# A change to a kernel

A Trainium2 kernel in raw Bass. Each change is traced through the code before it is run; then its result is given, and at the end why.

## The inputs

From the reference program:

~~~python
D_MODEL = 1024
BATCH = 1
SEQ = 256
DEPTH = 2
N_A_LAYERS = DEPTH // 2
N_B_LAYERS = DEPTH - N_A_LAYERS
CONV_WIDTH = 31
DIFF_HEADS = 8
DIFF_HEAD_DIM = 64
DIFF_V_DIM = 2 * DIFF_HEAD_DIM
ROT_DIM = DIFF_HEAD_DIM // 4
ROPE_THETA = 500000.0
Q_BLOCK = 128
MEM_TOKENS = 256
MEM_HEADS = 4
MEM_HEAD_DIM = D_MODEL // MEM_HEADS
FFN_HIDDEN = -(-(8 * D_MODEL) // (3 * 256)) * 256
RMS_EPS = 1e-6
LN_EPS = 1e-5
SUBLN_EPS = 1e-5
DEPTH_2 = 1
HEAD_DIM = 64
N_HEADS = D_MODEL // HEAD_DIM
NSA_HEADS = N_HEADS // 2
SWA_HEADS = N_HEADS - NSA_HEADS
NSA_KV = 2
NSA_GROUP = NSA_HEADS // NSA_KV
SWA_KV = 2
SWA_GROUP = SWA_HEADS // SWA_KV
MIX_WIDTH = (NSA_HEADS + SWA_HEADS) * HEAD_DIM
SWA_WINDOW = 128
NSA_WINDOW = 512
CMP_LEN = 32
CMP_STRIDE = 16
CMP_HIDDEN = 256
SLC_BLOCK = 64
SLC_TOPK = 16
NSA_BRANCHES = 3
BAND_QBLOCK = 128
SLC_QCHUNK = 64
D_FF = 2816
CONV_WIDTH_2 = 3
ROPE_THETA_2 = 10000.0
NEG = -1e30
BIG = 1e9
IN_WIDTH = int(sum(IN_SIZES))
def setup_inputs(seed=0):
    out = dict(first_inputs(seed))
    for name, value in second_inputs(seed + 1).items():
        if name != "x":
            out[name + "_2"] = value
    return out
def setup_inputs(seed=0):
    import zlib
    import numpy as np
    out = dict(_drawn_inputs(seed))
    spreads = {}
    factors = {'norm_mix': 3.047,
     'norm_mem': 8.0,
     'conv_b_pw1': 4.466,
     'conv_ln_b': 3.877,
     'kv_norm': 3.374,
     'diff_lambda_q1': 3.781,
     'diff_lambda_k1': 5.542,
     'diff_lambda_q2': 2.847,
     'diff_lambda_k2': 5.1,
     'diff_subln_g': 3.686,
     'swa_sinks_2': 4.062,
     'conv_b_2': 3.345}
    for name, (base, spread) in spreads.items():
        noise = np.random.default_rng([zlib.crc32(name.encode()), seed]).standard_normal(out[name].shape)
        drawn = base * np.exp(spread * noise) if base else spread * noise
        out[name] = __import__('jax').numpy.asarray(drawn.astype(out[name].dtype))
    for name, factor in factors.items():
        out[name] = (out[name] * factor).astype(out[name].dtype)
    return out
~~~

## The kernel

This version passes the check below. Parts that the changes do not touch are left out, as marked.

~~~python
import concourse.bass as bass
from concourse import mybir
from contextlib import ExitStack, contextmanager
import math
import numpy as np
F32 = mybir.dt.float32
F32R = mybir.dt.float32r
BF16 = mybir.dt.bfloat16
I32 = mybir.dt.int32
U32 = mybir.dt.uint32
ALU = mybir.AluOpType
ACT = mybir.ActivationFunctionType
AX_X = mybir.AxisListType.X
P = 128
D = 1024
S = 256
NT = S // P
DC = D // P
# ... lines 19 to 37 left out
RMS_EPS, LN_EPS, SUBLN_EPS = 1e-6, 1e-5, 1e-5
# ... lines 39 to 48 left out
T0, G0 = {}, {}
# ... lines 50 to 71 left out
        self.eng, self.sem, self.base, self.k, self.i, self.per = eng, sem, 0, 0, None, 0
    def link(self, ins):
        self.wait(self.mark(ins))
        return ins
    def mark(self, ins):
        ins.then_inc(self.sem, 1)
        self.k += 1
        return self.k
    def wait(self, k):
        at = self.base + k
        self.eng.wait_ge(self.sem, at if self.i is None else self.i * self.per + at)
    @contextmanager
    def loop(self, n, per, start=0):
        self.base += self.k
        self.k = 0
        if n - start == 1:
            yield start
            assert self.k == per, (self.k, per)
            self.base += per
        else:
            with self.eng.Fori(start, n) as i:
                self.i, self.per = i, per
                self.base -= start * per
                yield i
                assert self.k == per, (self.k, per)
                self.i = None
            self.base += n * per
        self.k = 0
@contextmanager
def loop(eng, n, start=0):
    if n - start == 1:
        yield start
    else:
        with eng.Fori(start, n) as i:
            yield i
class Steps:
    def __init__(self, sem, steps):
        self.sem, self.first, self.n = sem, {}, dict(steps)
        total = 0
        for name, n in steps:
            self.first[name] = total
            total += n
    def at(self, name, k=None):
        return self.first[name] + (self.n[name] if k is None else k)
def build(nc, weights, consts, x_in, mem_in, positions, out):
    ctx = ExitStack()
    with ctx:
        def sb(name, shape, dt=F32, where=ctx):
            return where.enter_context(nc.sbuf_tensor(name, shape, dt))
        def sem(name):
            return ctx.enter_context(nc.semaphore(name))
# ... lines 123 to 125 left out
        X = sb("X", [P, DC, S])
        SQ = sb("SQ", [P, DC, S])
# ... lines 128 to 131 left out
        cst = sb("cst", [P, NCONST])
        R = sb("R", [P, S])
        TG, TU = sb("TG", [P, 2, S + 2]), sb("TU", [P, 2, S + 2])
        SG = sb("SG", [P, 2, S])
# ... lines 136 to 145 stand in the diff
        gates = sb("gates", [P, NT, 24])
        HCm = sb("HCm", [P, 2, 2, 32])
        KCm, VCm = sb("KCm", [P, 16]), sb("VCm", [16, P])
        ident_b, causal_b, band_b = (sb(n, [P, P], BF16) for n in ("ident_b", "causal_b", "band_b"))
# ... lines 150 to 152 left out
        A = sb("A", [P, FC, S])
        Af = A[:, :, :].rearrange("p c s -> p (c s)")
        U = Af[:, 0:DC * (S + CONV - 1)].rearrange("p (c s) -> p c s", c=DC)
        UC = A[:, 10:18, :]
        FHf = FH[:, :, :].rearrange("p c s -> p (c s)")
        Ohi, Olo = FH[:, 0:8, :], FH[:, 8:16, :]
        V2 = Af[:, 16 * S:20 * S].rearrange("p (t n) -> p t n", t=NT)
# ... lines 160 to 164 left out
        acc = [ctx.enter_context(nc.psum_tensor(f"acc{j}", [P, 2, S], F32)) for j in range(2)]
        sc = ctx.enter_context(nc.psum_tensor("sc", [P, 4, 2 * S], F32))
        tp = ctx.enter_context(nc.psum_tensor("tp", [P, 2 * S], F32))
        st = ctx.enter_context(nc.psum_tensor("st", [P, 2 * S], F32))
        raw_loaded = [sem(f"raw_loaded{j}") for j in range(2)]
        cst_loaded, x_loaded, mem_loaded, pos_loaded = (sem(n) for n in ("cst_loaded", "x_loaded", "mem_loaded", "pos_loaded"))
# ... lines 171 to 177 stand in the diff
        consts_ready, conv_done, hid_ready, cmp_mm, cmp_ready = (sem(n) for n in ("consts_ready", "conv_done", "hid_ready", "cmp_mm", "cmp_ready"))
# ... lines 179 to 191 stand in the diff
                        ("z", 2), ("outn", 4), ("post", 4), ("up2", 11)])
# ... lines 193 to 198 stand in the diff
        ROTS = {"diffk": 4, "diffq": 4, "win": 7}
        ROT_SLOT = {"diffk": 8, "diffq": 0, "win": 0}
        KC_SLOT, Q_SLOT, KS_SLOT, KW_SLOT, KSW_SLOT, VC_SLOT = 0, 2, 10, 11, 12, 14
        def C(name, a=0, n=None):
            c0, width = C0[name]
            return cst[:, c0 + a:c0 + a + (width - a if n is None else n)]
        def mem_units(layer):
            units = []
            for h in range(MEM_HEADS):
                kv = 2 * DC + 8 * layer + 2 * h
# ... lines 209 to 327 left out
        def _(pe):
# ... lines 329 to 363 left out
            def stage(name, xhi, xlo, turned=False, source=None, norm_name=None, rotated=None):
                start = 0
                if source is not None:
# ... lines 367 to 369 left out
                    if h.n[source] == 4:
# ... lines 371 to 374 left out
                        for m in range(2):
                            mm = columns(0, xhi, xlo, m, range(6, KC), first=False, last=m == 1)
                    else:
                        pe.wait_ge(s_h, h.at(source))
                        for m in range(2):
                            mm = columns(0, xhi, xlo, m)
                    mm.then_inc(tile_done, 1)
                    if norm_name:
                        pe.wait_ge(s_sq, sq.at(SQ_OF[norm_name]))
                        norm_stats(norm_name)
# ... lines 385 to 392 stand in the diff
                for begin, end in ((start, NTILES[name] // 2),) if rotated is None else ((0, 1), (1, 2)):
                  with loop(pe, end, begin) as i:
                    for j in range(2):
                        tile_in(2 * i + (T0[name] + j))
                        pe.wait_ge(acc_free, 2 * i + (G0[name] + j + 1))
                        for m in range(2):
                            mm = columns(j, xhi, xlo, m, turned=turned)
# ... lines 400 to 404 left out
            def down(name, source):
                def group(i, g, follow=False):
                    pe.wait_ge(acc_free, 2 * i + (G0[name] + g + 1))
                    for part in range(3):
# ... lines 409 to 411 left out
                        for some in (ks[:4], ks[4:]):
                            if follow:
                                pe.wait_ge(s_h, h.at(source, some[-1] // 2 + 1))
                            for m in range(2):
                                for k in some:
                                    o = slice(m * P, (m + 1) * P)
                                    mm = three(acc[g][:, m, :], whi[j][:, k - 8 * part, o], wlo[j][:, k - 8 * part, o],
                                               FH[:, k, :], FL[:, k, :], m == k == 0, m == 1 and k == FC - 1)
                        mm.then_inc(tile_done, 1)
                group(0, 0, follow=True)
# ... lines 422 to 445 stand in the diff
                    if s in steps:
                        steps[s]()
                    if s < len(units):
# ... lines 449 to 451 left out
                        for m, (products, masks) in enumerate(u["S"]):
                            dst = sc[:, 2 * (n % 2) + m, :]
                            for k, (q, key) in enumerate(products):
                                mm = pe.matmul(dst[:, 0:u["keys"]], q, key, start=k == 0,
                                               stop=k == len(products) - 1 and not masks)
                            for k, (mask, c0, w) in enumerate(masks):
                                mm = pe.matmul(dst[:, c0:c0 + w], ident_b[:, :], mask if w < P else mask[:, :],
                                               start=False, stop=k == len(masks) - 1)
                        mm.then_inc(s_done, 1)
                    if 2 <= s < len(units) + 2:
# ... lines 462 to 465 left out
                        for m, c0, w, to in u["T"]:
                            mm = pe.transpose(tp[0:w, to:to + P], E[:, n % 3, m, c0:c0 + w], ident)
                        mm.then_inc(t_done, 1)
                    if s >= 3:
# ... lines 470 to 473 left out
                        for (rows, c0, w), v, (kn, p0, pw), first, last in u["PV"]:
                            dst = acc[g % 2][:, :, :].rearrange("p a b -> p (a b)")
                            mm = pe.matmul(dst[rows, c0:c0 + w], v, PT[0:kn, n % 2, p0:p0 + pw], start=first, stop=last)
# ... lines 477 to 481 left out
            wait_h("mem")
            stage("memk", H2hi, H2lo)
            def value_tile(k):
                tile_in(T0["memv"] + k)
                pe.wait_ge(acc_free, G0["memv"] + k + 1)
# ... lines 487 to 509 stand in the diff
                stage(f"memq{layer}", Hhi, Hlo, source=before, norm_name=f"mem{layer}")
                pe.wait_ge(acc_free, G0[f"attn_mem{layer}"] + 2)
                attention(f"attn_mem{layer}")
                stage(f"memo{layer}", Ohi, Olo, source=f"attn_mem{layer}")
                stage(f"gu{layer}", Hhi, Hlo, source=f"memo{layer}", norm_name=f"ffn{layer}")
                down(f"down{layer}", f"gu{layer}")
                if layer == 1:
# ... lines 517 to 522 stand in the diff
                attention("attn_diff")
                pe.wait_ge(s_sq, sq.at("attn_diff"))
                stats("sub", [(2 * hd + tt, [SQ[:, hd, :]], tt) for hd in range(DIFF_HEADS) for tt in range(NT)])
# ... lines 526 to 534 stand in the diff
                pe.wait_ge(acc_free, G0["cmp"] + kv + 1)
                for part in range(2):
                    tile_in(T0["cmp"] + 2 * kv + part)
                    for m in range(2):
                        for k in range(KC):
                            o = slice(m * P, (m + 1) * P)
                            z = [FHf[:, (2 * kv + l) * 480 + (8 * part + k) * 30:][:, 0:30] for l in range(2)]
                            mm = three(acc[kv][:, m, 0:30], whi[part][:, k, o], wlo[part][:, k, o], z[0], z[1],
                                       part == m == k == 0, part == m == 1 and k == KC - 1)
# ... lines 544 to 550 stand in the diff
                                  HCm[:, 0, m, hd * NCMP:(hd + 1) * NCMP], start=m == 0, stop=m == 1)
                for hd in range(2):
                    for m in range(2):
                        mm = pe.matmul(st[0:NCMP, P + 64 * hd:P + 64 * hd + 64], HCm[:, 1, m, hd * NCMP:(hd + 1) * NCMP],
                                       C("cmp_w2", 128 + 64 * m, 64), start=m == 0, stop=m == 1)
                mm.then_inc(cmp_mm, 1)
            pe.wait_ge(rot_used, ROT0["win"] + ROTS["win"])
            attention("attn_nsa", {4: compressed, 10: lambda: pe.wait_ge(cmp_ready, 1)})
            pe.wait_ge(s_sq, sq.at("attn_nsa"))
# ... lines 560 to 571 stand in the diff
            def split(load, j, done=None):
                act.wait_ge(raw_loaded[j], load)
# ... lines 574 to 577 left out
            def ahead(name, i, per, k, last=False):
                if not last:
                    t = T0[name] + k
                    split(16 * (per // 2) * i + 16 * (t // 2 + 2), k % 2, per * i + (t + 1))
# ... lines 582 to 589 left out
            def pair(t, c):
                return t[:, bass.ds(c, 2), :] if not isinstance(c, int) else t[:, c:c + 2, :]
# ... lines 592 to 689 left out
            def conv_products(i, base, b):
# ... lines 691 to 696 left out
                for k in range(CONV_ACT[b]):
# ... lines 698 to 701 left out
                    else:
                        src = U[:, bass.ds(c, 1), tap:tap + S].rearrange("p o s -> p (o s)")
# ... lines 704 to 719 left out
            with loop(act, 4) as i:
                for j in range(2):
                    ahead("memk", i, 2, j)
                    act.activation(pair(MKV, 4 * i + 2 * j), acc[j][:, :, :], ACT.Copy).then_inc(acc_free, 1)
                    conv_products(i, 3, j)
            def value_tile(k):
                ahead("memv", 0, 8, k)
                act.activation(pair(MKV, 2 * DC + 2 * k), acc[k % 2][:, :, :], ACT.Copy).then_inc(acc_free, 1)
            for k in (0, 1):
# ... lines 729 to 746 stand in the diff
                attention(f"attn_mem{layer}")
                residual(f"memo{layer}", 2, [(Hhi, f"g_ffn{layer}")])
                ffn(f"gu{layer}", ACT.Silu)
                if layer == 1:
# ... lines 751 to 756 left out
                for p in range(4):
                    act.wait_ge(s_given, given.at("sub", p + 1))
                    act.activation(Ohi[:, 2 * p:2 * p + 2, :], A[:, 2 * p:2 * p + 2, :], ACT.Copy,
                                   scale=gsub[:, 0:1]).then_inc(s_taken, 1)
# ... lines 761 to 788 left out
        def _(dve):
            ch = Chain(dve, dve_chain)
            link = ch.link
# ... lines 792 to 796 left out
            def ahead(name, i, per, k, last=False):
                if not last:
                    lower(k % 2, 2 * per * i + 2 * (T0[name] + k + 3))
            def tile(name, i, per, k):
                dve.wait_ge(tile_done, per * i + (T0[name] + k + 1))
            def col(name, c):
                return cst[:, bass.ds(c + C0[name][0], 1)] if not isinstance(c, int) else C(name, c, 1)
            def pair(t, c):
                return t[:, bass.ds(c, 2), :] if not isinstance(c, int) else t[:, c:c + 2, :]
            def both(ap):
                return ap.unsqueeze(1).broadcast_to((P, 2, S))
            def out_acc(ins):
                ins.then_inc(acc_free, 1)
            def lo_scaled(dst, src, hi, name, c):
                for k in range(2):
# ... lines 812 to 838 stand in the diff
                        for g in range(2):
                            def weights(ks):
# ... lines 841 to 867 left out
            def first_turn(eng_loop, norm_name):
                return ((0, 1), (1, eng_loop)) if norm_name and eng_loop > 1 else ((0, eng_loop),)
            def evacuate(name, i, j, ins, norm_name, more=None):
# ... lines 871 to 877 stand in the diff
                else:
                    out_acc(ins())
# ... lines 880 to 884 left out
            def rotate(before, name, i, j):
# ... lines 886 to 893 left out
                link(dve.tensor_tensor(out=turned, in0=sc[:, r % 2, :].rearrange("p (a b) -> p a b", a=2), in1=both(sin), op=ALU.mult))
                link(dve.tensor_tensor(out=q, in0=q, in1=both(cos), op=ALU.mult))
                dve.tensor_tensor(out=q, in0=q, in1=turned, op=ALU.add).then_inc(rot_used, 1)
# ... lines 897 to 903 stand in the diff
                                rotate(name, name, i, j)
                            elif before and j == 0:
                                rotate(before, name, i, j)
            def hidden_rest(name, i, src):
                dve.wait_ge(s_taken, 2 * i + taken.at(name, 2))
                dve.tensor_tensor(out=pair(FL, 2 * i), in0=src, in1=f(pair(FH, 2 * i)), op=ALU.subtract).then_inc(s_h, 1)
            def ffn(name, norm_name):
# ... lines 911 to 924 left out
            def short_conv(dst, src, c):
                before = [None, None]
                for tap in range(3):
                    for k in range(2):
# ... lines 929 to 932 left out
                        else:
                            ch.wait(before[k])
                            ins = dve.scalar_tensor_tensor(out=dst[:, k, :], in0=s_, scalar=w, in1=dst[:, k, :],
                                                           op0=ALU.mult, op1=ALU.add)
                        if tap < 2 or k == 0:
                            before[k] = ch.mark(ins)
                return ins
# ... lines 940 to 946 stand in the diff
                        def up_conv():
                            dve.wait_ge(acc_free, 2 * i + (G0[name] + 4))
                            ch.link(short_conv(up, TU, 4 * i + 2))
                        evacuate(name, i, 0, times_r(TG[:, :, 2:2 + S], 0), norm_name, gate_conv)
                        if start:
                            dve.wait_ge(s_given, 2 * i + given.at(name, 0))
# ... lines 953 to 956 left out
                        for k in range(2):
                            ins = dve.scalar_tensor_tensor(out=up[:, k, :], in0=up[:, k, :], scalar=col("cb2", 4 * i + (2 + k)),
# ... lines 959 to 962 left out
            def attention(name, steps={}):
                units, u0 = ATTN[name], U0[name]
                for s in range(len(units) + 6):
# ... lines 966 to 974 left out
                            link(dve.scalar_tensor_tensor(out=mx[:, r, :], in0=mx[:, r, :], scalar=u["scale"], in1=sinks,
                                                          op0=ALU.mult, op1=ALU.max))
# ... lines 977 to 979 left out
                            dve.tensor_scalar(nb[:, r, :], mx[:, r, :], -u["scale"], None, op0=ALU.mult).then_inc(nb_ready, 1)
                    if 1 <= s <= len(units):
# ... lines 982 to 1002 left out
                        if kind == "diff":
                            link(ins)
                            ins = dve.scalar_tensor_tensor(out=e[0], in0=e[1], scalar=rr[:, 1:2], in1=e[0],
# ... lines 1006 to 1031 left out
            dve.tensor_copy(ident_b[:, :], C("ident"))
# ... lines 1033 to 1066 left out
            def conv_chunk(i, base, between):
# ... lines 1068 to 1071 left out
                dst, before = [at(UC), dve_sum], [None, None]
                for tap in range(CONV - sum(CONV_ACT)):
# ... lines 1074 to 1082 left out
                    else:
                        ch.wait(before[k])
                        ins = dve.scalar_tensor_tensor(out=dst[k], in0=taps(tap), scalar=w, in1=dst[k], op0=ALU.mult, op1=ALU.add)
                    before[k] = ch.mark(ins)
                ch.wait(before[0])
                ch.link(dve.tensor_tensor(out=dst[0], in0=dst[0], in1=dst[1], op=ALU.add))
                dve.wait_ge(conv_share, i + (base + 2))
# ... lines 1090 to 1098 stand in the diff
                        dve.wait_ge(acc_free, 2 * i + (G0["pw1"] + 4))
                        dve.wait_ge(s_taken, i + taken.at("pw1", 1))
                        for k in range(2):
                            dve.scalar_tensor_tensor(out=U[:, bass.ds(2 * i + k, 1), CONV - 1:CONV - 1 + S].rearrange("p o s -> p (o s)"),
                                                     in0=TG[:, k, 2:2 + S], scalar=col("b_pw1", 4 * i + k), in1=SG[:, k, :],
                                                     op0=ALU.add, op1=ALU.mult).then_inc(u_ready, 1)
# ... lines 1105 to 1108 left out
                    else:
                        second_tile()
                        gated()
# ... lines 1112 to 1146 stand in the diff
                                rotate(before, name, i, j)
# ... lines 1148 to 1170 stand in the diff
                    dve.tensor_tensor(out=q, in0=sc[:, p, :].rearrange("p (a b) -> p a b", a=2), in1=q, op=ALU.mult).then_inc(s_given, 1)
                for p in range(4):
                    dve.wait_ge(s_taken, taken.at("sub", p + 1))
# ... lines 1174 to 1180 stand in the diff
                for p in range(4):
                    dve.wait_ge(s_taken, taken.at(name, p + 1))
                    lo_scaled(pair(dst, 2 * p), pair(src, 2 * p), pair(hi, 2 * p), gain, 2 * p).then_inc(s_h, 1)
            norm("final")
            for c in range(DC):
                ins = dve.scalar_tensor_tensor(out=X[:, c, :], in0=X[:, c, :], scalar=C("g_final", c, 1), in1=R[:, :],
                                               op0=ALU.mult, op1=ALU.mult)
# ... lines 1188 to 1194 stand in the diff
                if kv:
                    dve.wait_ge(s_h, h.at("z", kv))
                    dve.wait_ge(acc_free, G0["win"] + 8 + 2)
                z = ZT.rearrange("p (j h c) -> p j h c", j=16, h=2)
                for hd in range(2):
                    for half in range(2):
                        rows = slice(64 * half, 64 * half + 64)
                        for jh in range(2):
                            at = (slot0 + hd) * S + half + 16 * jh
                            src = Af[rows, at:at + 16 * NCMP].rearrange("p (c j two) -> p j c two", j=8, two=2)[:, :, :, 0]
# ... lines 1205 to 1213 stand in the diff
                dve.wait_ge(s_given, given.at("z", kv + 1))
                dve.wait_ge(s_taken, taken.at("z", kv + 1))
                dve.tensor_tensor(out=FHf[:, (2 * kv + 1) * 480:(2 * kv + 2) * 480], in0=ZT,
                                  in1=f(FHf[:, 2 * kv * 480:(2 * kv + 1) * 480]), op=ALU.subtract).then_inc(s_h, 1)
# ... lines 1218 to 1222 left out
            def compressed():
                dve.wait_ge(cmp_mm, 1)
                dve.tensor_copy(KCm[:, 0:NCMP], st[:, 0:NCMP])
# ... lines 1226 to 1233 stand in the diff
                o = pair(A, Q_SLOT + 2 * p)
# ... lines 1235 to 1241 stand in the diff
                for c in range(DC):
                    link(dve.scalar_tensor_tensor(out=M2[:, c, :], in0=M2[:, c, :], scalar=C(gain, c, 1), in1=R[:, :],
                                                  op0=ALU.mult, op1=ALU.mult))
                    if c % 2:
                        dve.tensor_tensor(out=pair(X, c - 1), in0=pair(X, c - 1), in1=pair(M2, c - 1), op=ALU.add).then_inc(done, 1)
            add_normed("g_post2", s_given)
# ... lines 1248 to 1254 stand in the diff
            add_normed("g_fpost2", x_final)
def column_tile(w, cols, k0=0):
    part = w[k0:k0 + KC * P][:, cols]
# ... lines 1258 to 1276 left out
        for layer in range(2):
            plain(w[name][layer])
    plain(w["conv_w_pw2"][0])
    for layer in range(2):
# ... lines 1281 to 1291 left out
    win = w["w_in_2"][0]
    at = np.cumsum([0, 512, 128, 128, 128, 128, 128, 128, 24, 512, 128, 128])
    q_n, k_c, v_c, k_s, v_s, k_w, v_w, g_n, q_w, k_sw, v_sw = (int(a) for a in at[:-1])
    pairs = [hd for c in range(4) for hd in (c, 4 + c)]
    both = lambda c: column_tile(win, rng(c, 64) * 2 + rng(c + 64, 64) * 2)
# ... lines 1297 to 1306 left out
    for kv in range(2):
# ... lines 1308 to 1358 left out
    for tt in range(NT):
# ... lines 1360 to 1384 left out
~~~

## The check

Each version is built for the chip and then run in the instruction-level simulator with its race detector on. The run must end, and the outputs must be finite and agree with the reference within bounds. A version can fail by a data race, a semaphore race, a deadlock, NaN or inf, wrong values, a read of memory that it has not written, or a refusal by the build. The simulator fills memory that was never written with NaN and refuses most reads of bytes that still belong to an earlier tile. The race detector takes semaphore waits and drains, with what follows from them, as order. Queue order serves between TensorE's matmuls and transposes, except in the row-tile case below; on another engine it does not order a compute instruction's write after an earlier compute instruction's read, whatever the distance. It also counts as data races, when nothing orders them, two engines on one PSUM bank and 32-partition quadrant, reads included; two matmuls from different row tiles of one tiling mode into one bank and quadrant; and two Pool instructions in which different Q7 cores both read or both write the same 16 partitions, the cores being counted from each operand's start partition. A wait on an engine's compute instruction covers its earlier compute instructions. Most reads of SBUF or PSUM bytes last written under another tensor's name are refused, padding included.

## Change 1, to the kernel above

~~~diff
--- before.py
+++ after.py
@@ -136,10 +136,10 @@
         E = sb("E", [P, 3, 2, S])
         PT = sb("PT", [P, 2, 2 * S])
         rope_c, rope_s = sb("rope_c", [P, S]), sb("rope_s", [P, S])
-        ones = sb("ones", [P, 1])
-        rt = sb("rt", [P, 15, 16])
-        nw = sb("nw", [P, 4, 16])
-        nwi = sb("nwi", [P, 16], I32)
+        ones = sb("ones", [P, P])
+        rt = sb("rt", [P, 4, 16])
+        nw = sb("nw", [P, 3, S])
+        nwi = sb("nwi", [P, S], I32)
         mx, nb, sm, rs = (sb(n, [P, 2, 2]) for n in ("mx", "nb", "smx", "rs"))
         sk, ske = sb("skm", [P, 2, 2]), sb("ske", [P, 2, 2])
         lam, gsub = sb("lamt", [P, 4]), sb("gsub", [P, 1])
@@ -171,7 +171,8 @@
         hi_out, lo_dve, lo_pool = sem("hi_out"), sem("lo_dve"), sem("lo_pool")
         tile_done, acc_free = sem("tile_done"), sem("acc_free")
         s_given, s_taken, s_sq, s_h = sem("given"), sem("taken"), sem("sq_ready"), sem("h_ready")
-        stat_ready, rt_ready, spread_ready, spread_used = (sem(n) for n in ("stat_ready", "rt_ready", "spread_ready", "spread_used"))
+        stat_ready, rt_ready, spread_ready, st_used = (sem(n) for n in ("stat_ready", "rt_ready", "spread_ready", "st_used"))
+        tokens_ready = sem("tokens_ready")
         s_done, nb_ready, exp_done, p_ready = sem("s_done"), sem("nb_ready"), sem("exp_done"), sem("p_ready")
         t_done, pt_ready, pv_done = sem("t_done"), sem("pt_ready"), sem("pv_done")
         rot_ready, rot_used = sem("rot_ready"), sem("rot_used")
@@ -179,13 +180,13 @@
         x_final, out_done, u_ready = sem("x_final"), sem("out_done"), sem("u_ready")
         prod_ready, prod_used, conv_share = sem("prod_ready"), sem("prod_used"), sem("conv_share")
         dve_chain, act_chain, pool_chain = sem("dve_chain"), sem("act_chain"), sem("pool_chain")
-        given = Steps(s_given, [("lam", 1), ("rope", 1), ("ln_sq", 1), ("ln", 4), ("gu0", 11), ("sub", 4), ("gu1", 11),
+        given = Steps(s_given, [("lam", 1), ("rope", 1), ("ln_sq", 4), ("ln", 4), ("gu0", 11), ("sub", 4), ("gu1", 11),
                                 ("final", 4), ("z", 2), ("outn", 4), ("post", 4), ("up2", 22)])
         taken = Steps(s_taken, [("x0", 1), ("mem", 1), ("lam", 1), ("rope", 1), ("pw1", 4), ("ln", 4), ("pw2", 4),
                                 ("attn_mem0", 4), ("memo0", 4), ("gu0", 22), ("down0", 4), ("sub", 4), ("diffo", 4),
                                 ("attn_mem1", 4), ("memo1", 4), ("gu1", 22), ("final", 4), ("z", 2), ("gates", 1),
                                 ("outn", 4), ("post", 4), ("up2", 22)])
-        sq = Steps(s_sq, [("mix0", 1), ("ln", 1), ("pw2", 4), ("memo0", 4), ("down0", 4), ("attn_diff", 8), ("diffo", 4),
+        sq = Steps(s_sq, [("mix0", 1), ("ln", 4), ("pw2", 4), ("memo0", 4), ("down0", 4), ("attn_diff", 8), ("diffo", 4),
                           ("memo1", 4), ("down1", 4), ("final", 4), ("attn_nsa", 8), ("wout", 4), ("post", 4), ("down2", 4)])
         h = Steps(s_h, [("x0", 1), ("mem", 1), ("ln", 4), ("pw2", 4), ("attn_mem0", 4), ("memo0", 4), ("gu0", 11),
                         ("down0", 4), ("sub", 4), ("diffo", 4), ("attn_mem1", 4), ("memo1", 4), ("gu1", 11), ("final", 4),
@@ -193,6 +194,7 @@
         NORMS = ["mix0", "ln_mu", "ln_var", "mem0", "ffn0", "attn1", "sub", "mem1", "ffn1", "final", "pre2", "out2",
                  "post2", "fpre2", "fpost2"]
         N0 = {name: k for k, name in enumerate(NORMS)}
+        RT = {"sub": 0, "out2": 1, "attn1": 2, "pre2": 3}
         SQ_OF = {"mix0": "mix0", "mem0": "pw2", "ffn0": "memo0", "attn1": "down0", "mem1": "diffo", "ffn1": "memo1",
                  "pre2": "final", "fpre2": "post"}
         ROT0 = {"diffk": 0, "diffq": 4, "win": 8}
@@ -385,8 +387,6 @@
                     tile_in(T0[name] + 1)
                     pe.wait_ge(acc_free, G0[name] + 2)
                     columns(1, xhi, xlo, 0)
-                    if norm_name:
-                        spread(norm_name)
                     columns(1, xhi, xlo, 1).then_inc(tile_done, 1)
                     if name in ROT0:
                         turn_back(name, name, 0, 1)
@@ -422,24 +422,34 @@
                 group(0, 1)
                 for g in range(2):
                     group(1, g)
+            def norm_stats(name, src=SQ, ready=None):
+                if N0[name] > 0:
+                    pe.wait_ge(st_used, N0[name])
+                for k in range(DC):
+                    if ready:
+                        ready(k)
+                    mm = pe.matmul(st[:, 0:S], ones[:, :], src[:, k, :], start=k == 0, stop=k == DC - 1)
+                mm.then_inc(stat_ready, 1)
+            def norm(name, before):
+                norm_stats(name, SQ, lambda k: pe.wait_ge(s_sq, sq.at(before, k // 2 + 1)) if k % 2 == 0 else None)
+            def to_tokens(name):
+                pe.wait_ge(st_used, N0[name] + 1)
+                pe.wait_ge(acc_free, G0[{"attn1": "diffk", "pre2": "win"}[name]] + 3)
+                for tt in range(NT):
+                    mm = pe.matmul(st[:, tt:tt + 1], R[0:1, tt * P:(tt + 1) * P], ones[0:1, 0:1], start=True, stop=True)
+                mm.then_inc(tokens_ready, 1)
             def stats(name, jobs):
-                if N0[name] > 0:
-                    pe.wait_ge(spread_used, N0[name])
+                pe.wait_ge(st_used, N0[name])
                 for col, chunks, tt in jobs:
                     for n, ap in enumerate(chunks):
                         mm = pe.matmul(st[:, col:col + 1], ap[:, tt * P:(tt + 1) * P], ones[:, 0:1],
                                        start=n == 0, stop=n == len(chunks) - 1)
                 mm.then_inc(stat_ready, 1)
-            def spread(name, jobs=None):
-                pe.wait_ge(rt_ready, N0[name] + 1)
-                for col, dst in jobs or [(tt, st[:, tt * P:(tt + 1) * P]) for tt in range(NT)]:
-                    mm = pe.matmul(dst, rt[:, N0[name], col:col + 1].broadcast_to((P, P)), ident, start=True, stop=True)
+            def spread(name, jobs):
+                pe.wait_ge(rt_ready, RT[name] + 1)
+                for col, dst in jobs:
+                    mm = pe.matmul(dst, rt[:, RT[name], col:col + 1].broadcast_to((P, P)), ident, start=True, stop=True)
                 mm.then_inc(spread_ready, 1)
-            def norm_stats(name, src=SQ):
-                stats(name, [(tt, [src[:, k, :] for k in range(DC)], tt) for tt in range(NT)])
-            def norm(name, src=SQ):
-                norm_stats(name, src)
-                spread(name)
             def attention(name, steps={}):
                 units, u0 = ATTN[name], U0[name]
                 for s in range(len(units) + 3):
@@ -487,23 +497,12 @@
                 for m in range(2):
                     mm = columns(k % 2, H2hi, H2lo, m, turned=True)
                 mm.then_inc(tile_done, 1)
-            value_tile(0)
-            value_tile(1)
-            pe.wait_ge(spread_used, N0["ln_mu"])
-            for k in range(DC):
-                pe.wait_ge(conv_done, 1 + k + 1)
-                for tt in range(NT):
-                    mm = pe.matmul(st[:, tt:tt + 1], UC[:, k, tt * P:(tt + 1) * P], ones[:, 0:1],
-                                   start=k == tt == 0, stop=k == DC - 1 and tt == NT - 1)
-            mm.then_inc(stat_ready, 1)
-            value_tile(2)
-            spread("ln_mu")
+            for k in (0, 1, 2):
+                value_tile(k)
+            norm_stats("ln_mu", UC, lambda k: pe.wait_ge(conv_done, 1 + k + 1))
             value_tile(3)
-            pe.wait_ge(s_sq, sq.at("ln"))
-            norm_stats("ln_var")
-            value_tile(4)
-            spread("ln_var")
-            for k in (5, 6, 7):
+            norm("ln_var", "ln")
+            for k in (4, 5, 6, 7):
                 value_tile(k)
             stage("pw2", Ohi, Olo, source="ln")
             for layer, before in ((0, "pw2"), (1, "diffo")):
@@ -517,6 +516,7 @@
                     break
                 stage("diffk", Hhi, Hlo, source="down0", norm_name="attn1")
                 stage("diffq", H2hi, H2lo, rotated="diffk")
+                to_tokens("attn1")
                 stage("diffv", Hhi, Hlo, turned=True, rotated="diffq")
                 pe.wait_ge(acc_free, G0["attn_diff"] + 2)
                 pe.wait_ge(rot_used, ROT0["win"])
@@ -526,9 +526,9 @@
                 spread("sub", [(2 * hd + tt, sc[:, hd // 2, (hd % 2) * S + tt * P:][:, 0:P])
                                for hd in range(DIFF_HEADS) for tt in range(NT)])
                 stage("diffo", Ohi, Olo, source="sub")
-            pe.wait_ge(s_sq, sq.at("down1"))
-            norm("final")
+            norm("final", "down1")
             stage("win", Hhi, Hlo, source="final", norm_name="pre2")
+            to_tokens("pre2")
             stage("winv", Hhi, Hlo, turned=True)
             for kv in range(2):
                 pe.wait_ge(s_h, h.at("z", kv + 1))
@@ -544,7 +544,7 @@
                     mm.then_inc(tile_done, 1)
             def compressed():
                 pe.wait_ge(hid_ready, 2)
-                pe.wait_ge(spread_used, N0["pre2"] + 1)
+                pe.wait_ge(st_used, N0["pre2"] + 1)
                 for hd in range(2):
                     for m in range(2):
                         pe.matmul(st[64 * hd:64 * hd + 64, 0:NCMP], C("cmp_w2", 64 * m, 64),
@@ -560,12 +560,10 @@
             stats("out2", [(2 * b + tt, [SQ[:, 4 * b + k, :] for k in range(4)], tt) for b in range(2) for tt in range(NT)])
             spread("out2", [(2 * b + tt, sc[:, 0, b * S + tt * P:][:, 0:P]) for b in range(2) for tt in range(NT)])
             stage("wout", Ohi, Olo, source="outn")
-            pe.wait_ge(s_sq, sq.at("wout"))
-            norm("post2")
+            norm("post2", "wout")
             stage("up2", Hhi, Hlo, source="post", norm_name="fpre2")
             down("down2", "up2")
-            pe.wait_ge(s_sq, sq.at("down2"))
-            norm("fpost2")
+            norm("fpost2", "down2")
         @block.scalar
         def _(act):
             ac = Chain(act, act_chain)
@@ -729,18 +727,18 @@
                 value_tile(k)
                 conv_products(0, 7, k)
             value_tile(2)
-            act.wait_ge(s_given, given.at("ln_sq"))
-            act.activation(SQ[:, :, :], UC, ACT.Square).then_inc(s_sq, 1)
-            for k in (3, 4, 5):
-                value_tile(k)
+            for p in range(4):
+                act.wait_ge(s_given, given.at("ln_sq", p + 1))
+                act.activation(pair(SQ, 2 * p), pair(UC, 2 * p), ACT.Square).then_inc(s_sq, 1)
+            value_tile(3)
             for p in range(4):
                 act.wait_ge(s_given, given.at("ln", p + 1))
                 for c in range(2 * p, 2 * p + 2):
-                    ln = ac.mark(act.activation(SQ[:, c, :], UC[:, c, :], ACT.Silu, scale=C("ln_g", c, 1), bias=C("ln_b", c, 1)))
-                if p % 2:
-                    value_tile(6 + p // 2)
-                ac.wait(ln)
+                    ac.link(act.activation(SQ[:, c, :], UC[:, c, :], ACT.Silu, scale=C("ln_g", c, 1), bias=C("ln_b", c, 1)))
                 act.activation(Ohi[:, 2 * p:2 * p + 2, :], SQ[:, 2 * p:2 * p + 2, :], ACT.Copy).then_inc(s_taken, 1)
+                if p != 2:
+                    value_tile((4, 5, None, 6)[p])
+            value_tile(7)
             residual("pw2", 2, [(Hhi, "g_mem0")])
             for layer in range(2):
                 plain(f"memq{layer}")
@@ -812,27 +810,25 @@
                     ins = dve.scalar_tensor_tensor(out=dst[:, k, :], in0=src[:, k, :], scalar=col(name, c + k),
                                                    in1=f(hi[:, k, :]), op0=ALU.mult, op1=ALU.subtract)
                 return ins
-            def rsqrt(name, n, div, eps):
+            def inverse_root(name, n, div, eps, dst):
                 dve.wait_ge(stat_ready, N0[name] + 1)
-                v, y, a, b = (nw[:, q, 0:n] for q in range(4))
-                link(dve.tensor_scalar(v, st[:, 0:n], 1.0 / div, eps, op0=ALU.mult, op1=ALU.add))
+                v, y, a = (nw[:, q, 0:n] for q in range(3))
+                dve.tensor_scalar(v, st[:, 0:n], 1.0 / div, eps, op0=ALU.mult, op1=ALU.add).then_inc(st_used, 1)
+                dve.wait_ge(st_used, N0[name] + 1)
                 link(dve.tensor_scalar(nwi[:, 0:n], v.bitcast(I32), 1, None, op0=ALU.logical_shift_right))
                 link(dve.tensor_scalar(y.bitcast(I32), nwi[:, 0:n], -1, 0x5F3759DF, op0=ALU.mult, op1=ALU.add))
                 for step in range(3):
-                    dst = y if step < 2 else rt[:, N0[name], 0:n]
                     link(dve.scalar_tensor_tensor(out=a, in0=y, scalar=-0.5, in1=v, op0=ALU.mult, op1=ALU.mult))
-                    link(dve.tensor_tensor(out=b, in0=a, in1=y, op=ALU.mult))
-                    ins = dve.scalar_tensor_tensor(out=dst, in0=b, scalar=1.5, in1=y, op0=ALU.add, op1=ALU.mult)
+                    link(dve.tensor_tensor(out=a, in0=a, in1=y, op=ALU.mult))
+                    ins = dve.scalar_tensor_tensor(out=y if step < 2 else dst, in0=a, scalar=1.5, in1=y, op0=ALU.add, op1=ALU.mult)
                     if step < 2:
                         link(ins)
-                ins.then_inc(rt_ready, 1)
-            def take_spread(name):
-                dve.wait_ge(spread_ready, N0[name] + 1)
-                dve.tensor_copy(R[:, :], st[:, 0:S]).then_inc(spread_used, 1)
-                dve.wait_ge(spread_used, N0[name] + 1)
-            def norm(name):
-                rsqrt(name, NT, D, RMS_EPS)
-                take_spread(name)
+                return ins
+            NORM_LINKS = 2 + 3 * 3
+            def norm(name, eps=RMS_EPS):
+                link(inverse_root(name, S, D, eps, R[:, :]))
+            def norm_columns(name, n, div, eps):
+                inverse_root(name, n, div, eps, rt[:, RT[name], 0:n]).then_inc(rt_ready, 1)
             def residual(name, per, outs, last_stage=False):
                 for start, stop in ([(0, 2)] if not last_stage else [(0, 1), (1, 2)]):
                     with loop(dve, stop, start) as i:
@@ -871,7 +867,7 @@
                 tile(name, i, 2, j)
                 if norm_name and j == 0 and isinstance(i, int) and i == 0:
                     ahead(name, i, 2, j)
-                    take_spread(norm_name)
+                    norm(norm_name)
                     out_acc(ins())
                     if more:
                         more()
@@ -897,7 +893,8 @@
             def project(name, dst, norm_name=None, before=None):
                 turns = first_turn(NTILES[name] // 2, norm_name or name in ROT0)
                 for start, stop in turns:
-                    with ch.loop(stop, 0 if name not in ROT0 else 4 if start or before else 2, start) as i:
+                    links = (0 if name not in ROT0 else 4 if start or before else 2) + (0 if start or not norm_name else NORM_LINKS)
+                    with ch.loop(stop, links, start) as i:
                         for j in range(2):
                             evacuate(name, i, j, times_r(pair(dst, 4 * i + 2 * j), j), norm_name)
                             if name in ROT0 and (start or j):
@@ -940,7 +937,7 @@
             def conv_ffn(name, norm_name):
                 up = E[:, 1, :, :]
                 for start, stop in first_turn(11, norm_name):
-                    with ch.loop(stop, 5 + 6, start) as i:
+                    with ch.loop(stop, 5 + 6 + (0 if start else NORM_LINKS), start) as i:
                         def gate_conv():
                             dve.wait_ge(acc_free, 2 * i + (G0[name] + 3))
                             short_conv(E[:, 0, :, :], TG, 4 * i).then_inc(s_given, 1)
@@ -1090,9 +1087,8 @@
                 dve.tensor_tensor(out=dst[0], in0=dst[0], in1=pool_sum[:, 0, :], op=ALU.add).then_inc(conv_done, 1)
                 dve.wait_ge(conv_done, i + (base + 2))
             links = CONV - sum(CONV_ACT) + 1
-            rsqrt("mix0", NT, D, RMS_EPS)
             for start, stop in first_turn(4, "mix0"):
-                with ch.loop(stop, links if start else 0, start) as i:
+                with ch.loop(stop, links if start else NORM_LINKS, start) as i:
                     def second_tile():
                         evacuate("pw1", i, 1, times_r(TU[:, :, 2:2 + S], 1), "mix0")
                     def gated():
@@ -1112,35 +1108,38 @@
             with ch.loop(4, links) as i:
                 conv_chunk(i, 3, {tap: (lambda k=k: ahead("memk", i, 2, k)) for k, tap in enumerate((4, 15))})
             conv_chunk(0, 7, {tap: (lambda k=k: ahead("memv", 0, 8, k)) for k, tap in enumerate((4, 15))})
+            ahead("memv", 0, 8, 2)
             dve.wait_ge(stat_ready, N0["ln_mu"] + 1)
-            dve.tensor_scalar(rt[:, N0["ln_mu"], 0:NT], st[:, 0:NT], 1.0 / D, None, op0=ALU.mult).then_inc(rt_ready, 1)
-            ahead("memv", 0, 8, 2)
-            take_spread("ln_mu")
-            all8 = lambda ap: ap.unsqueeze(1).broadcast_to((P, DC, S))
-            dve.tensor_tensor(out=UC, in0=UC, in1=all8(R[:, :]), op=ALU.subtract).then_inc(s_given, 1)
+            for p in range(4):
+                u = pair(UC, 2 * p)
+                ins = dve.scalar_tensor_tensor(out=u, in0=both(st[:, 0:S]), scalar=-1.0 / D, in1=u, op0=ALU.mult, op1=ALU.add)
+                ins.then_inc(s_given, 1)
+            dve.wait_ge(s_given, given.at("ln_sq"))
+            dve.sem_inc(st_used, 1)
             ahead("memv", 0, 8, 3)
-            rsqrt("ln_var", NT, D, LN_EPS)
-            ahead("memv", 0, 8, 4)
-            take_spread("ln_var")
-            dve.wait_ge(s_given, given.at("ln_sq"))
+            norm("ln_var", LN_EPS)
             for p in range(4):
-                dve.tensor_tensor(out=UC[:, 2 * p:2 * p + 2, :], in0=UC[:, 2 * p:2 * p + 2, :], in1=both(R[:, :]), op=ALU.mult)\
-                    .then_inc(s_given, 1)
-            ahead("memv", 0, 8, 5)
+                dve.tensor_tensor(out=pair(UC, 2 * p), in0=pair(UC, 2 * p), in1=both(R[:, :]), op=ALU.mult).then_inc(s_given, 1)
             for p in range(4):
-                if p % 2:
-                    ahead("memv", 0, 8, 6 + p // 2)
+                if p < 3:
+                    ahead("memv", 0, 8, 4 + p)
                 dve.wait_ge(s_taken, taken.at("ln", p + 1))
                 dve.tensor_tensor(out=Olo[:, 2 * p:2 * p + 2, :], in0=SQ[:, 2 * p:2 * p + 2, :],
                                   in1=f(Ohi[:, 2 * p:2 * p + 2, :]), op=ALU.subtract).then_inc(s_h, 1)
+            ahead("memv", 0, 8, 7)
+            dve.wait_ge(acc_free, G0["pw2"] + 2)
             residual("pw2", 2, [(Hhi, Hlo, "g_mem0")])
+            def to_tokens(name):
+                dve.wait_ge(tokens_ready, RT[name] - 1)
+                link(dve.tensor_copy(rt[:, RT[name], 0:NT], st[:, 0:NT]))
             def values(name, dst, norm_name, before):
+                to_tokens(norm_name)
                 for start, stop in ((0, 1), (1, 2)):
                     with loop(dve, stop, start) as i:
                         for j in range(2):
                             tile(name, i, 2, j)
                             for tt in range(NT):
-                                ins = dve.tensor_scalar(dst(i, j, tt), acc[j][:, tt, :], rt[:, N0[norm_name], tt:tt + 1], None, op0=ALU.mult)
+                                ins = dve.tensor_scalar(dst(i, j, tt), acc[j][:, tt, :], rt[:, RT[norm_name], tt:tt + 1], None, op0=ALU.mult)
                             out_acc(ins)
                             ahead(name, i, 2, j)
                             if start == j == 0:
@@ -1148,23 +1147,20 @@
             def slot(t, c):
                 return t[:, bass.ds(c, 1), :].rearrange("p o s -> p (o s)") if not isinstance(c, int) else t[:, c, :]
             for layer in range(2):
-                rsqrt(f"mem{layer}", NT, D, RMS_EPS)
                 project(f"memq{layer}", A, f"mem{layer}")
                 dve.wait_ge(acc_free, G0[f"attn_mem{layer}"] + 2)
                 attention(f"attn_mem{layer}")
                 residual(f"memo{layer}", 2, [(Hhi, Hlo, f"g_ffn{layer}")])
-                rsqrt(f"ffn{layer}", NT, D, RMS_EPS)
                 ffn(f"gu{layer}", f"ffn{layer}")
                 if layer == 1:
                     break
                 residual("down0", 6, [(Hhi, Hlo, "g_kv"), (H2hi, H2lo, "g_mix1")])
-                rsqrt("attn1", NT, D, RMS_EPS)
                 project("diffk", A[:, 8:16, :], "attn1")
                 project("diffq", A[:, 0:8, :], before="diffk")
                 values("diffv", lambda i, j, tt: slot(MKV, 4 * i + (2 * DC + 2 * j + tt)), "attn1", "diffq")
                 attention("attn_diff")
-                rsqrt("sub", 16, P, SUBLN_EPS)
-                dve.wait_ge(spread_ready, N0["sub"] + 1)
+                norm_columns("sub", 16, P, SUBLN_EPS)
+                dve.wait_ge(spread_ready, RT["sub"] + 1)
                 dve.wait_ge(acc_free, G0["attn_diff"] + 8 + 2)
                 for p in range(4):
                     q = A[:, 2 * p:2 * p + 2, :]
@@ -1174,7 +1170,6 @@
                     q = slice(2 * p, 2 * p + 2)
                     dve.scalar_tensor_tensor(out=Olo[:, q, :], in0=A[:, q, :], scalar=gsub[:, 0:1], in1=f(Ohi[:, q, :]),
                                              op0=ALU.mult, op1=ALU.subtract).then_inc(s_h, 1)
-                dve.sem_inc(spread_used, 1)
                 residual("diffo", 2, [(Hhi, Hlo, "g_mem1")])
             residual("down1", 6, [])
             def lower_chunks(name, dst, src, hi, gain):
@@ -1188,7 +1183,6 @@
                 if c % 2:
                     ins.then_inc(s_given, 1)
             lower_chunks("final", Hlo, X, Hhi, "g_pre2")
-            rsqrt("pre2", NT, D, RMS_EPS)
             project("win", A, "pre2")
             dve.wait_ge(rot_used, ROT0["win"] + 1)
             for kv, slot0 in enumerate((KC_SLOT, VC_SLOT)):
@@ -1205,9 +1199,11 @@
                             pe_ = C("pe", 16 * kv + 8 * jh, 8)[rows, :].unsqueeze(2).broadcast_to((64, 8, NCMP))
                             ins = dve.tensor_tensor(out=z[rows, 8 * jh:8 * jh + 8, hd, :], in0=src, in1=pe_, op=ALU.add)
                 ins.then_inc(s_given, 1)
+                if kv == 0:
+                    to_tokens("pre2")
                 tile("winv", 0, 2, kv)
                 for tt in range(NT):
-                    ins = dve.tensor_scalar(V2[:, tt, kv * S:(kv + 1) * S], acc[kv][:, tt, :], rt[:, N0["pre2"], tt:tt + 1],
+                    ins = dve.tensor_scalar(V2[:, tt, kv * S:(kv + 1) * S], acc[kv][:, tt, :], rt[:, RT["pre2"], tt:tt + 1],
                                             None, op0=ALU.mult)
                 out_acc(ins)
                 ahead("winv", 0, 2, kv)
@@ -1226,8 +1222,8 @@
                 dve.tensor_copy(VCm[0:NCMP, :], st[0:NCMP, P:2 * P]).then_inc(cmp_ready, 1)
             dve.wait_ge(s_taken, taken.at("gates"))
             attention("attn_nsa", {7: compressed})
-            rsqrt("out2", 4, D // 2, RMS_EPS)
-            dve.wait_ge(spread_ready, N0["out2"] + 1)
+            norm_columns("out2", 4, D // 2, RMS_EPS)
+            dve.wait_ge(spread_ready, RT["out2"] + 1)
             dve.wait_ge(acc_free, G0["attn_nsa"] + 8 + 2)
             for p in range(4):
                 b = p // 2
@@ -1235,7 +1231,6 @@
                 dve.tensor_tensor(out=o, in0=both(sc[:, 0, b * S:(b + 1) * S]), in1=o, op=ALU.mult)\
                     .then_inc(s_given, 1)
             lower_chunks("outn", Olo, A[:, Q_SLOT:Q_SLOT + 8, :], Ohi, "g_out2")
-            dve.sem_inc(spread_used, 1)
             residual("wout", 2, [])
             norm("post2")
             def add_normed(gain, done):
@@ -1248,7 +1243,6 @@
             lower_chunks("post", Hlo, X, Hhi, "g_fpre2")
             dve.memset(TG[:, :, 0:2], 0.0)
             link(dve.memset(TU[:, :, 0:2], 0.0))
-            rsqrt("fpre2", NT, D, RMS_EPS)
             conv_ffn("up2", "fpre2")
             residual("down2", 6, [], last_stage=True)
             norm("fpost2")
~~~

### Trace

1. Hunks in order.
- SBUF: `ones` becomes [P,P], `rt` [P,4,16], `nw` [P,3,S], `nwi` [P,S].
- Semaphores: `st_used` replaces `spread_used`; `tokens_ready` is new. Steps `ln_sq` and sq `ln` go from 1 to 4. `RT` maps sub, out2, attn1, pre2 to 0..3.
- PE: `stage` loses `spread`. `norm_stats` writes column sums to every partition of `st[:, 0:S]`. `to_tokens` writes `st[:, tt]`. `spread` is indexed by `RT`, and the memv tiles are reordered.
- - ACT: four Squares; value tiles 4..7 move.
- DVE: `inverse_root` works on S columns, `NORM_LINKS` enters chain counts, LayerNorm is rewritten, and `to_tokens` copies `st` to `rt`.

2. Space. Old bytes per partition: 4+960+256+64 = 1284. New: 512+256+3072+1024 = 4864. Growth is 3580 bytes. `FH`, `FL` and the weight buffers are declared in left-out lines, so no total can be formed. Nothing printed shows an overflow.

3. Values. With `ones` [128,128] stationary, `st[p, s]` is the sum over partitions and chunks of `src[:, k, s]`, equal in all p. The output is 256 fp32 in one bank, with start at k=0 and stop at k=7. `R` then equals the old spread row. Who fills all 128 columns of `ones`? Its memset is in left-out lines and decides nothing from the print.

4. Can `stat_ready` and `st_used` drift? NORMS runs mix0=0, ln_mu=1, ln_var=2, ..., fpost2=14. PE produces one `stat_ready` per name in that order. `inverse_root` adds one `st_used`, and ln_mu adds one by `dve.sem_inc(st_used, 1)`. For ln_mu, PE waits 1, given by mix0. For ln_var it waits 2, given after `dve.wait_ge(s_given, given.at("ln_sq"))`, so all four PSUM reads are complete. For sub it waits 6 (through attn1), and for fpost2, 14. The removed `sem_inc(spread_used, 1)` lines for sub and out2 are matched by increments inside `inverse_root`; their spreads go to `sc`, not `st`. Counts agree.

5. Does `to_tokens` read `R` early? `acc_free` at G0+3 marks the first tile evacuated: pw1 uses G0+4 after its second tile. `norm(norm_name)` stands before `out_acc(ins())`, with its final write linked, so R is complete at diffk or win +3. `st_used` N0+1 covers the DVE read of `st`. The two K=1 matmuls share one row tile and write columns 0 and 1. The second start clears only bits; the Trainium skill's PSUM page says data stay. `tokens_ready` is 1 for attn1 (RT 2-1) and 2 for pre2 (RT 3-1), as DVE waits.

6. `st_used` is not incremented after the DVE token copy. Can PE overwrite `st` during it? For attn1, the linked copy precedes every diffv `out_acc`; PE then waits `acc_free` at G0["attn_diff"]+2 before the sub stats. For pre2, the copy precedes the winv tile 0 `out_acc`; PE's cmp waits `G0["cmp"] + kv + 1`, and `compressed` waits `hid_ready` 2 beyond that. Both are ordered.

7. Is the token `R` overwritten while PE reads it? DVE waits `tokens_ready` before continuing, and later norms come after it.

8. Chain counts. `norm`: two links for nwi and y, six for the two `a` operations over three steps, two for y in steps 0 and 1, one final: 11. `NORM_LINKS` = 2+9 = 11. The first win or diffk turn has 2+11, later turns 4; memq has 11 then 0. pw1 has 11 on its first turn with no conv chunk, `links` later. up2 has 5+6+11 then 11. `ffn` has its loop in left-out lines; its chain use cannot be checked there.

9. Scratch hazards inside `inverse_root`. v is written, then `st_used` N0+1 is waited, which covers all earlier DVE instructions, including R's readers. `out=a, in0=a` and `out=y, in1=y` run elementwise on identical addresses. After `norm_columns` the last operation is unlinked, but the next call writes v first, which that operation does not read, and then waits. Closed.

10. Semaphores for sub and out2: `rt_ready` reaches 1 and 2, PE waits RT+1 = 1 and 2, and `spread_ready` is waited at 1 and 2. Consistent.

11. LayerNorm. `both(st[:, 0:S])` times -1/D plus u gives the centred value, with one PSUM input and one SBUF input. PE has finished reading `UC`, since `stat_ready` 2 is waited. ACT Square p waits `ln_sq` p+1. PE waits sq `ln` 1..4 at k=0,2,4,6. DVE rewrites `UC` after `stat_ready` 3, hence after all Squares. ACT overwrites `SQ` by Silu after `ln` increments, hence after PE read it. `ac.link` precedes the `Ohi` copy.

12. Does the new memv order lock up? PE tiles 0,1,2: tile 2 needs `ahead` 0, inside DVE's conv chunk 7, and ACT's split in value_tile(0); neither needs the ln_mu stats. ln_mu waits `conv_done` up to 9, produced by that chunk. DVE `ahead` 2 needs ACT's value_tile(2), fed by PE tile 2. Tile 3 uses `ahead` 1. ACT squares, then takes tile 3; `ahead` 3 follows. PE tiles 4 and 5 have `ahead` 2 and 3. At p=0, ACT takes tile 4 and DVE does `ahead` 4; at p=1, 5. DVE's `ahead` 6 waits for ACT at p=3, whose `ln` increments came before this DVE loop. `ahead` 7 follows ACT tile 7, fed by `ahead` 5. No cycle. Pool's weight lines are left out and unchanged.

13. `acc_free` is incremented by ACT for memv and by DVE afterwards. ACT tile 7 now comes late: could its increment race DVE's first pw2 one? `dve.wait_ge(acc_free, G0["pw2"] + 2)` stands before `residual("pw2")`, so all ACT increments are in. Closed.

14. `norm("final","down1")` and its fellows wait sq 1..4 at even k, matching pair-wise Squares; the last wait equals the old full wait. mix0 has sq and h entries; its stage call is in a left-out line.

15. Weighing. The riskiest new access is PE's read of `R[0:1, ...]` with its overwrite of `st`; it is closed by `acc_free` at G0+3, `st_used` at N0+1 and the `tokens_ready` wait. What remains is space and left-out users of `rt` or `ones`, and no printed line shows a fault there. The forecast is a pass.

Verdict before the run: it passes the check (chance of passing: 83 in 100).

### Result

The version passed the check.

## Why change 1 passed

A near version failed with a semaphore race:

~~~text
SemaphoreRace: DVE (I-10063) increments semaphore 110:acc_free from 26 to 27 and is not ordered after PE (I-1003)'s wait for it >= 26, which can be met by Activation (I-7470) (incremented it to 26) and also by this update: on hardware the wait may pass after either.
~~~

From that version to this one:

~~~diff
--- before.py
+++ after.py
@@ -1128,4 +1128,5 @@
                                   in1=f(Ohi[:, 2 * p:2 * p + 2, :]), op=ALU.subtract).then_inc(s_h, 1)
             ahead("memv", 0, 8, 7)
+            dve.wait_ge(acc_free, G0["pw2"] + 2)
             residual("pw2", 2, [(Hhi, Hlo, "g_mem0")])
             def to_tokens(name):
~~~

The easiest place to break is the handover of `acc_free` from ACT to DVE. Before, ACT ran `value_tile(6 + p // 2)` ahead of the last `Ohi` copy. DVE's wait for `taken.at("ln", p + 1)` at p=3 therefore covered ACT's last memv increment. Now `value_tile(7)` follows that copy, and no `s_taken` wait covers it. `ahead("memv", 0, 8, 7)` likely does not either, since ACT calls its own `ahead` before the evacuating activation; `lower` is left out.

PE does pw2's first tile, then waits `G0[name] + 2` for its second. DVE could free the first tile before ACT's last increment, so either could meet that wait. The near version's message shows this: DVE moves `acc_free` from 26 to 27, unordered after PE's wait for 26, which Activation's increment meets. The only differing line, `dve.wait_ge(acc_free, G0["pw2"] + 2)`, makes DVE wait for ACT's 26 first. The rule behind the message, for a `>=` wait and increments of 1 as here: an increment that the wait did not count must be ordered after that wait or after the increments that the wait counted.

The `st` and `R` handovers hold through `st_used`, `tokens_ready` and `acc_free`.

On a chip. No chip run of this version is shown, and a pass in the simulator leaves that open.

The trace in hindsight. The forecast was right. Step 13 decided it: it asked whether ACT's late tile 7 increment races DVE's first pw2 one and closed that with the line the near version lacks. It did not name the order that was lost, the `s_taken` wait at p=3. One aside is false: step 14 says `mix0` has sq and h entries, but the printed `h` list has `x0` and no `mix0`; only `sq` has `mix0`. Nothing in the forecast rests on it. Step 15 ranks PE's read of `R[0:1, ...]` as riskiest, while the near version's run shows the counter handover was the fragile place. The result settles the doubts over space (step 2), the fill of `ones` (step 3), the chain count in `ffn` (step 8) and pw1's stage call (step 14), all resting on left-out lines.

To carry over. When a change moves one engine's last increment of a shared counter past the signal that another engine awaited, check that the second engine's own increments are still ordered after that one.
